# A change to a kernel

A Trainium2 kernel in raw Bass. Each change is traced through the code before it is run; then its result is given, and at the end why.

## The inputs

From the reference program:

~~~python
D_MODEL = 1024
BATCH = 1
SEQ = 256
DEPTH = 1
D_MIX = D_MODEL
N_MIXERS = 4
GROUP_W = D_MIX // N_MIXERS
HEAD_DIM = 64
N_HEADS_GROUP = GROUP_W // HEAD_DIM
QK_SCALE = HEAD_DIM ** -0.5
POOL_WINDOWS = (2, 4, 8, 16)
POOL_CH = GROUP_W // len(POOL_WINDOWS)
MAX_WINDOW = 16
RWKV_DECAY_LORA = 64
RWKV_A_LORA = 64
RWKV_GATE_LORA = 128
RWKV_COLS = 3 * GROUP_W + RWKV_DECAY_LORA + RWKV_A_LORA + RWKV_GATE_LORA
RWKV_GN_EPS = 64e-5
GLA_GATE_LORA = 16
GLA_GATE_TAU = 16.0
GLA_COLS = 4 * GROUP_W + GLA_GATE_LORA
CHUNK = 64
D_IN = GROUP_W + 4 * GROUP_W + RWKV_COLS + GLA_COLS
D_FF = 2816
NORM_EPS = 1e-6
GATE_FLOOR = 1e-30
DEPTH_2 = 2
GRID_W = 64
NA_HEADS = 16
NA_HEAD_DIM = D_MODEL // NA_HEADS
NA_WIN_H = 8
NA_WIN_W = 16
MLA_HEADS = 16
MLA_Q_LORA = D_MODEL // 4
MLA_KV_LORA = D_MODEL // 8
MLA_NOPE = 64
MLA_ROPE = 32
MLA_V = 64
ROPE_THETA = 10000.0
Q_BLOCK = 128
FFN_DIM = 2816
N_EXPERTS = 8
TOP_K = 2
EXPERT_DIM = 1792
_drawn_inputs = setup_inputs
def setup_inputs(seed=0):
    out = dict(first_inputs(seed))
    for name, value in second_inputs(seed + 1).items():
        if name != "x":
            out[name + "_2"] = value
    return out
def setup_inputs(seed=0):
    import zlib
    import numpy as np
    out = dict(_drawn_inputs(seed))
    spreads = {}
    factors = {'pool_b': 6.183,
     'rwkv_k_k': 3.78,
     'rwkv_ln_b': 8.0,
     'na_rpb_2': 4.934,
     'mla_q_norm_2': 8.0,
     'mla_kv_norm_2': 8.0,
     'final_norm_2': 5.563}
    for name, (base, spread) in spreads.items():
        noise = np.random.default_rng([zlib.crc32(name.encode()), seed]).standard_normal(out[name].shape)
        drawn = base * np.exp(spread * noise) if base else spread * noise
        out[name] = __import__('jax').numpy.asarray(drawn.astype(out[name].dtype))
    for name, factor in factors.items():
        out[name] = (out[name] * factor).astype(out[name].dtype)
    return out
~~~

## The kernel

This version passes the check below. Parts that the changes do not touch are left out, as marked.

~~~python
from contextlib import ExitStack
import numpy as np
import concourse.bass as bass
from concourse import mybir
F32 = mybir.dt.float32
F32R = mybir.dt.float32r
BF16 = mybir.dt.bfloat16
U32 = mybir.dt.uint32
ALU = mybir.AluOpType
ACT = mybir.ActivationFunctionType
AX_X = mybir.AxisListType.X
P = 128
T = 256
D = 1024
KT = D // P
NB = T // P
CW = 256
CHUNK = KT * CW
FFN_UNITS = 2816 // CW
EXPERTS = 8
EXPERT_UNITS = 1792 // CW
G = 256
GT = G // P
HD = 64
# ... lines 25 to 27 left out
MIX_TILES = 26
GLA_LORA = 16
ADA_W = 384
ADA_UNITS = 2 * 6 * D // ADA_W
MODS = 6 * KT
AH = 16
# ... lines 34 to 36 left out
QL, ROPE, QH = 256, 32, 96
# ... lines 38 to 40 left out
VECTORS = [
# ... lines 42 to 47 left out
NVEC = sum(n for _, n in VECTORS)
VEC = {}
for _name, _n in VECTORS:
    VEC[_name] = sum(VECTORS[i][1] for i in range(len(VEC)))
def shape_constants():
# ... lines 53 to 89 left out
    def pack(parts):
        at, where = 0, {}
# ... lines 92 to 96 left out
class Lane:
    def __init__(self, sem):
        self.sem, self.n, self.queue, self.seen = sem, 0, [], {}
    def mark(self):
        return (self.sem, self.n)
    def wait(self, *marks):
        for m in marks:
            if m is None:
                continue
            sem, value = m
            if value > 0 and self.seen.get(sem.name, 0) < value:
                self.seen[sem.name] = value
                self.queue.append(lambda e, s=sem, v=value: e.wait_ge(s, v))
    def step(self, make, *after):
        self.wait(*after)
        self.n += 1
        self.queue.append(lambda e: make(e).then_inc(self.sem, 1))
        return self.mark()
    def plain(self, make):
        self.queue.append(make)
    def loop(self, first, end, body):
        def run(e):
            with e.Fori(first, end) as i:
                body(e, i)
# ... lines 121 to 124 left out
def build_program(nc, a, out):
    (_, MAIN), (_, ATT) = shape_constants()
    stack = ExitStack()
    with stack:
        def sb(name, shape, dt=F32, ctx=stack):
            return ctx.enter_context(nc.sbuf_tensor("sb_" + name, shape, dt))
        def sem(name):
            return stack.enter_context(nc.semaphore(name))
        bank = [stack.enter_context(nc.psum_tensor(f"bank{i}", [P, 512], F32)) for i in range(8)]
        pe, act, dve, pool, sp = (Lane(sem("done_" + n)) for n in ("pe", "act", "dve", "pool", "sp"))
# ... lines 135 to 138 left out
        xn = sb("xn", [P, KT, T])
        xhi = sb("xhi", [P, KT, T], F32R)
        xlo = sb("xlo", [P, KT, T], F32R)
# ... lines 142 to 145 left out
        ada_raw = sb("ada_raw", [P, KT, ADA_W])
# ... lines 147 to 150 left out
        vec = sb("vec", [P, NVEC])
        rstd = sb("rstd", [P, 2, T])
        zero = sb("zero", [P, 512], BF16)
        def C(name, p0=0, p1=P):
            at, n = MAIN[name]
            return cst[p0:p1, at:at + n]
        def V(name, i=0, p0=0, p1=P):
            return vec[p0:p1, VEC[name] + i:VEC[name] + i + 1]
        ident, ones = C("ident"), C("ones")
        def dma(lane, dst, src, name, *after):
            s = sem("in_" + name)
            lane.wait(*after)
            lane.queue.append(lambda e: e.dma_start(dst, src).then_inc(s, 16))
            return (s, 16)
        def meet():
            marks = [l.mark() for l in (pe, act, dve, pool)]
            for l in (pe, act, dve, pool):
                l.wait(*marks)
            return marks
        got_x = dma(act, x[:, :, :], a["x"], "x")
        got_vec = dma(act, vec[:, :], a["vec"], "vec")
        got_cst = dma(act, cst[:, :], a["cst"], "cst")
        for l in (pe, act, dve, pool):
            l.wait(got_vec, got_cst)
        m_zero = pool.step(lambda e: e.memset(zero[:, :], 0.0))
        m_cact = act.step(lambda e: e.activation(cact[:, :], vec[:, VEC["c_2"]:VEC["c_2"] + KT], ACT.Silu), got_vec)
        dve.wait(m_cact)
        pe.wait(m_zero)
        s_raw = [sem(f"raw_landed{s}") for s in range(3)]
        s_hi = [sem(f"high_ready{s}") for s in range(3)]
        s_lo = [sem(f"low_ready{s}") for s in range(3)]
        s_used = [sem(f"weights_used{s}") for s in range(3)]
        uses = [0, 0, 0]
        for s in range(3):
            pe.plain(lambda e, s=s: e.sem_inc(s_used[s], 1))
            act.plain(lambda e, s=s: e.sem_inc(s_hi[s], 1))
            dve.plain(lambda e, s=s: e.sem_inc(s_lo[s], 1))
        def load(e, s, n, src):
            e.wait_ge(s_lo[s], n + 1)
            e.dma_start(raw[s][:, :], src).then_inc(s_raw[s], 16)
        def high(e, s, n):
            e.wait_ge(s_raw[s], 16 * n + 16)
            e.wait_ge(s_used[s], n + 1)
            e.activation(whi[s][:, :], raw[s][:, :], ACT.Copy).then_inc(s_hi[s], 1)
        def low(e, s, n):
            e.wait_ge(s_hi[s], n + 2)
            e.tensor_tensor(wlo[s][:, :], raw[s][:, :], whi[s][:, :], ALU.subtract).then_inc(s_lo[s], 1)
        def product(e, dst, w, x_parts, first, last, skip=False):
            (wh, wl), (xh, xl) = w, x_parts
            e.matmul(dst, wh, xh, start=first, stop=False, skip_group_check=skip)
            e.matmul(dst, wh, xl, start=False, stop=False, skip_group_check=skip)
            return e.matmul(dst, wl, xh, start=False, stop=last, skip_group_check=skip)
# ... lines 203 to 214 stand in the diff
        def inv_root(dst, src, scale, eps, *after):
# ... lines 216 to 239 stand in the diff
        for l, s in ((pe, s_adr), (dve, s_ada), (act, s_silu), (dve, s_mult), (dve, s_hlo)):
            l.plain(lambda e, s=s: e.sem_inc(s, 1))
# ... lines 242 to 260 stand in the diff
                e.wait_ge(s_used[C_], b0[C_] + j + 1)
                e.activation(hhi[:, :, :], h[:, :, :], ACT.Copy).then_inc(s_hhi, 1)
            def a_silu(e, j):
                e.wait_ge(s_used[A_], b0[A_] + j + 2)
                e.wait_ge(s_mult, u0 + j + 1)
                e.activation(sil[:, :, :], GATE[:, :], ACT.Silu).then_inc(s_silu, 1)
            def v_hlo(e, j):
                e.wait_ge(s_hhi, u0 + j + 1)
                e.tensor_tensor(hlo[:, :, :], h[:, :, :], hhi[:, :, :], ALU.subtract).then_inc(s_hlo, 1)
            def v_mult(e, j):
                e.wait_ge(s_used[B_], b0[B_] + j + 2)
                e.wait_ge(s_hlo, u0 + j + 1)
                e.wait_ge(s_silu, u0 + j + 2)
                if weight is None:
                    e.tensor_tensor(h[:, :, :], sil[:, :, :], UP[:, :], ALU.mult).then_inc(s_mult, 1)
                else:
                    e.tensor_tensor(h[:, :, :], sil[:, :, :], UP[:, :], ALU.mult).then_inc(s_ctmp, 1)
                    e.wait_ge(s_ctmp, j + 1)
                    e.tensor_tensor(h[:, :, :], h[:, :, :], weight(j), ALU.mult).then_inc(s_mult, 1)
            def v_ada(e, j):
                e.wait_ge(s_ada_raw, 16 * (ada_first + j) + 16)
                e.wait_ge(s_adr, ada_first + j + 1)
                c0 = (ada_first + j) * (KT - 1)
                e.tensor_scalar(ada_acc[:, :], ada_raw[:, 0, :], cact[:, 0:1], None, ALU.mult).then_inc(s_chain, 1)
                for k in range(1, KT):
                    e.wait_ge(s_chain, c0 + k)
                    e.scalar_tensor_tensor(ada_acc[:, :], ada_raw[:, k, :], cact[:, k:k + 1], ada_acc[:, :],
                                           ALU.mult, ALU.add).then_inc(s_ada if k == KT - 1 else s_chain, 1)
            def p_ada(e, j):
                e.wait_ge(s_ada, ada_first + j + 2)
                for i in range(ADA_W // P):
# ... lines 292 to 302 stand in the diff
            def p_down(e, j):
                e.wait_ge(s_lo[C_], b0[C_] + j + 2)
                e.wait_ge(s_hlo, u0 + j + 2)
                for m in range(KT):
                    for k in range(2):
                        l = product(e, bank[m // 2][:, (m % 2) * T:(m % 2 + 1) * T],
                                    wtile(C_, k * D + m * P), (hhi[:, k, :], hlo[:, k, :]),
# ... lines 310 to 316 stand in the diff
                a_silu(e, j)
                if more:
                    high(e, A_, b0[A_] + j + 1)
                    high(e, B_, b0[B_] + j + 1)
            def dve_body(e, j, more=True):
                v_hlo(e, j - 1)
                low(e, C_, b0[C_] + j - 1)
                if has_ada(j):
                    v_ada(e, j)
                if more:
                    low(e, A_, b0[A_] + j + 1)
                v_mult(e, j)
                if more:
                    low(e, B_, b0[B_] + j + 1)
            def pe_body(e, j):
                p_gate(e, j, A_, GATE, s_silu)
                p_gate(e, j, B_, UP, s_mult)
# ... lines 334 to 343 stand in the diff
                if j == 0:
                    act.plain(lambda e: a_silu(e, 0))
            act.loop(1, n - 1, act_body)
            act.plain(lambda e: act_body(e, n - 1, False))
            act.plain(lambda e: a_hhi(e, n - 1))
            act.plain(lambda e: high(e, C_, b0[C_] + n - 1))
            dve.plain(lambda e: low(e, A_, b0[A_]))
            dve.plain(lambda e: low(e, B_, b0[B_]))
            if has_ada(0):
                dve.plain(lambda e: v_ada(e, 0))
            dve.plain(lambda e: low(e, A_, b0[A_] + 1))
            dve.plain(lambda e: v_mult(e, 0))
            dve.plain(lambda e: low(e, B_, b0[B_] + 1))
            dve.loop(1, n - 1, dve_body)
# ... lines 358 to 368 stand in the diff
            pe.loop(1, n - 1, pe_body)
            pe.plain(lambda e: pe_body(e, n - 1))
            pe.plain(lambda e: p_down(e, n - 1))
            for b in range(4):
# ... lines 373 to 379 stand in the diff
                nth = uses[s]
                uses[s] += 1
                sp.plain(lambda e, s=s, nth=nth, c=c: load(e, s, nth, w[c]))
# ... lines 383 to 392 stand in the diff
                                            k == 0, k == KT - 1)
                            else:
                                o = dst[:, m * CW:(m + 1) * CW]
                                wh, wl = (z[s][:, k * CW:(k + 1) * CW] for z in (whi, wlo))
                                xh, xl = (z[:, k, m * P:(m + 1) * P] for z in (xhi, xlo))
                                l = product(e, o, (xh, xl), (wh, wl), k == 0, k == KT - 1)
                    l.then_inc(s_used[s], 1)
                pe.plain(run)
                done.append((s_used[s], nth + 2))
                if c >= 2:
                    marks.append(evac(c - 2, bank[4 + (c - 2) % 3], done[c - 2]))
            for c in range(max(n - 2, 0), n):
# ... lines 405 to 423 stand in the diff
                    if gate is None:
                        r = dve.step(lambda e, k=k, src=src: e.tensor_tensor(x[:, k, :], src, x[:, k, :], ALU.add), m)
                    else:
                        r = dve.step(lambda e, k=k, src=src: e.scalar_tensor_tensor(
                            x[:, k, :], src, gate(k), x[:, k, :], ALU.mult, ALU.add), m)
# ... lines 429 to 451 stand in the diff
            return mt
# ... lines 453 to 481 stand in the diff
                def run(e, lane=lane):
                    for item in lane.queue:
                        item(e)
                attach(run)
def token_mixer(env, m_in):
    a, sb, bank, pe, act, dve, pool = (env[n] for n in ("a", "sb", "bank", "pe", "act", "dve", "pool"))
    C, V, ident, ones, dma, meet = (env[n] for n in ("C", "V", "ident", "ones", "dma", "meet"))
    linear, square_sum, inv_root, rstd, y = (env[n] for n in ("linear", "square_sum", "inv_root", "rstd", "xn"))
    with ExitStack() as outer:
        meet()
        p = sb("p", [P, MIX_TILES, T], ctx=outer)
# ... lines 493 to 501 left out
        w_lora = [dma(act, lora[0:64, 0, :], a["rwkv_w2"], "rwkv_w2", m_z),
                  dma(act, lora[64:128, 1, :], a["rwkv_a2"], "rwkv_a2", m_z),
                  dma(act, g2[:, :], a["rwkv_g2"], "rwkv_g2"),
                  dma(act, gw2[:, :], a["gla_w2"], "gla_w2"),
                  dma(act, wga[:, :, :], a["w_in_ga"], "w_in_ga")]
        w_pool = [dma(act, wp[i % 2 * 64:i % 2 * 64 + 64, i // 2, i % 2 * 64:i % 2 * 64 + 64],
                      a["pool_w"][i], f"pool_w{i}", m_zp) for i in range(4)]
        def evac(c, b, m):
            dst = p[:, 2 * c:2 * c + 2, :]
            src = b[:, :].rearrange("p (k t) -> p k t", k=2)
# ... lines 512 to 521 stand in the diff
        for l in (pe, act, dve, pool):
            l.wait(*ready, *w_lora, *w_pool)
        def TT(lane, o, i0, i1, op, *after):
            return lane.step(lambda e: e.tensor_tensor(o, i0, i1, op), *after)
        def TS(lane, o, i0, s1, s2, op0, op1, *after):
            if op1 is None:
                return lane.step(lambda e: e.tensor_scalar(o, i0, s1, None, op0), *after)
            return lane.step(lambda e: e.tensor_scalar(o, i0, s1, s2, op0, op1), *after)
        def STT(o, i0, s, i1, op0, op1, *after):
            return dve.step(lambda e: e.scalar_tensor_tensor(o, i0, s, i1, op0, op1), *after)
        def AC(o, i, f, *after, bias=None, scale=None):
            kw = {}
            if bias is not None:
                kw["bias"] = bias
            if scale is not None:
                kw["scale"] = scale
            return act.step(lambda e: e.activation(o, i, f, **kw), *after)
        def MM(o, l, r, start, stop, *after):
            return pe.step(lambda e: e.matmul(o, l, r, start=start, stop=stop), *after)
        def to_tokens(src, dst, b, *after):
            for i in range(GT):
                for blk in range(NB):
                    o = bank[b][:, blk * T + i * P:blk * T + (i + 1) * P]
                    m = pe.step(lambda e, o=o, i=i, blk=blk: e.transpose(o, src[:, i, blk * P:(blk + 1) * P], ident),
                                *after)
# ... lines 547 to 573 left out
        def gated_attention(q, k, g, vt, dst, *after):
            with ExitStack() as c2:
# ... lines 576 to 589 left out
                for n, w in enumerate(levels):
                    e_, pair = ex[n % 2], n % 2
                    if w:
# ... lines 593 to 601 left out
                        wait = (m4, m5)
                    else:
                        kk_, qq_, wait = kf, qf, tuple(after)
                    for hh in range(MH):
                        hp, ti = hh % 2 * HD, hh // 2 * T
                        bk = bank[2 * pair + hh % 2]
                        if w < P:
                            for blk in range(NB):
                                o = bk[:, (hh // 2) * T + blk * P:(hh // 2) * T + (blk + 1) * P]
                                mm = MM(o, kk_[hp:hp + HD, ti + blk * P:ti + (blk + 1) * P],
                                        qq_[hp:hp + HD, ti + blk * P:ti + (blk + 1) * P], True, True,
                                        *wait, m_cp[pair])
                        else:
                            o = bk[:, (hh // 2) * P:(hh // 2 + 1) * P]
                            mm = MM(o, kk_[hp:hp + HD, ti:ti + P], qq_[hp:hp + HD, ti + P:ti + 2 * P],
                                    True, True, *wait, m_cp[pair])
# ... lines 618 to 643 left out
        dve.wait(pool.step(lambda e: e.memset(unit[:, :], 1.0)))
        gate = sb("gate", [P, GT, T], ctx=outer)
# ... lines 646 to 656 left out
        m1 = dve.step(lambda e: e.reciprocal(lbs[:, 2:4], lbs[:, 0:2]), m0)
        m1 = TT(dve, lbs[:, 0:2], lbs[:, 0:2], lbs[:, 2:4], ALU.mult, m1)
        m1 = TT(dve, lbs[:, 4:6], lbs[:, 0:2], lbs[:, 0:2], ALU.subtract, m1)
# ... lines 660 to 666 left out
        m1 = TS(dve, gate[:, :, :], hf, 1e-30, None, ALU.max, None, mf)
# ... lines 668 to 700 left out
        with ExitStack() as c3:
# ... lines 702 to 724 left out
            for i in range(GT):
                mc = dve.step(lambda e, i=i: e.tensor_tensor_scan(cum[:, i, :], C("chunkkeep"), gate[:, i, :], 0.0,
# ... lines 727 to 765 left out
            mt = [to_tokens(qr[:, :, 0, :], kkt[:, :, :], 3, mq1),
# ... lines 767 to 776 left out
            mc_ = sb("mc", [P, NCH, HD], ctx=c3)
# ... lines 778 to 784 left out
            for ti in range(GT):
# ... lines 786 to 788 left out
                for n, (hh, blk) in enumerate(probs):
                    if n == 2:
                        pe.wait(m[-1])
# ... lines 792 to 814 left out
                for w in (2, 4, 8, 16, 32):
                    if w == 2:
                        ml = TT(pool, akt[:, :, :], abt[:, :, :], bc4(C("level2")), ALU.mult, m_abt, mz)
                    for n in range(4):
                        mx = MM(bank[0][:, n * P:(n + 1) * P], akt[:, n, :], inv[:, n, :], True, True, ml, m_i, m_abt)
                    if w < 32:
                        ml = TT(pool, akt[:, :, :], abt[:, :, :], bc4(C(f"level{2 * w}")), ALU.mult, mx)
                    mx = AC(xx[:, :, :], b3(0), ACT.Copy, mx, m_it)
# ... lines 823 to 842 left out
                for c in (0, 2, 1):
                    if c == 1:
                        pe.wait(m2)
# ... lines 846 to 854 left out
                for c in range(NCH - 1):
                    for hh in range(2):
                        e0 = c * RCHUNK + RCHUNK - 1
                        m3_ = STT(mc_[hs(hh), c, :], C("ident")[hs(hh), hh * HD:(hh + 1) * HD],
                                  wi[hs(hh), ti, e0:e0 + 1], bank[3][hs(hh), c * HD:(c + 1) * HD],
                                  ALU.mult, ALU.add, m1)
                ms_ = dve.step(lambda e: e.tensor_copy(
                    st[:, 1:, :], bank[4][:, 0:(NCH - 1) * HD].rearrange("p (c v) -> p c v", v=HD)), m2)
                for c in (1, 2):
# ... lines 864 to 866 left out
                    ms_ = TT(dve, st[:, c + 1, :], bank[0][:, c * HD:(c + 1) * HD], st[:, c + 1, :], ALU.add, mm_)
# ... lines 868 to 871 left out
                m1 = AC(oo[:, ti, :], bank[2][:, 0:T], ACT.Copy, mo_)
                m2 = TT(dve, oo[:, ti, RCHUNK:], bank[6][:, RCHUNK:T], oo[:, ti, RCHUNK:], ALU.add, m1, mm_)
# ... lines 874 to 876 left out
            m1 = STT(oo[:, :, :], bank[0][:, :].rearrange("p (k t) -> p k t", k=2), -1.0 / HD, oo[:, :, :],
                     ALU.mult, ALU.add, m1)
            mr = head_rstd(rstd[:, :, :], oo[:, :, :], 1.0 / HD, 64e-5, m1)
            for i in range(GT):
                m1 = STT(oo[:, i, :], oo[:, i, :], V("rwkv_ln_w", i), rstd[:, i, :], ALU.mult, ALU.mult, mr)
                m1 = STT(oo[:, i, :], oo[:, i, :], V("rwkv_ln_b", i), r[:, i, :], ALU.add, ALU.add, m1)
                m_rwkv = TT(dve, r[:, i, :], oo[:, i, :], y[:, 4 + i, :], ALU.mult, m1)
            meet()
# ... lines 885 to 893 stand in the diff
def attend(env, ctx, tag, scores, values, scale, bias, m_ready, order=None):
    sb, bank, pe, act, dve, pool = (env[n] for n in ("sb", "bank", "pe", "act", "dve", "pool"))
    ident, y = env["ident"], env["xn"]
    s = [env["h"], env["sil"], sb(f"s2_{tag}", [P, NB, T], ctx=ctx)]
    pt = [env["rstd"], sb(f"pt_{tag}", [P, NB, T], ctx=ctx)]
    mx = sb(f"mx_{tag}", [P, AH, 4], ctx=ctx)
    m_exp, m_nrm, m_pv, m_tr, m_out = {}, {}, {}, {}, {}
    m_sread, m_tread = {}, {}
    def softmax(i):
# ... lines 903 to 906 left out
        if bias is not None:
            for q in range(NB):
                m1 = dve.step(lambda e, q=q: e.tensor_tensor_reduce(
                    sb_[:, q, :], bk[:, q * T:(q + 1) * T], bias[:, q, i, :], 1.0, -3e38, ALU.add, ALU.max,
                    mx[:, i, q:q + 1]), m, m_tr.get(i - 3))
            src = sb_[:, :, :]
        else:
            src = bk[:, :].rearrange("p (q t) -> p q t", q=NB)
            m1 = dve.step(lambda e: e.reduce_max(mx[:, i, 0:2], src, AX_X), m)
        m1 = dve.step(lambda e: e.tensor_scalar(mx[:, i, 0:2], mx[:, i, 0:2], -scale, None, ALU.mult), m1)
        m_sread[i] = m1
        for q in range(NB):
            m2 = act.step(lambda e, q=q: e.activation(sb_[:, q, :], src[:, q, :], ACT.Exp, bias=mx[:, i, q:q + 1],
                                                      scale=scale, accum_out=mx[:, i, 2 + q:3 + q]),
                          m1, m_tr.get(i - 3))
        if bias is None:
            m_sread[i] = m2
        m3 = dve.step(lambda e: e.reciprocal(mx[:, i, 2:4], mx[:, i, 2:4]), m2)
        for q in range(NB):
            m3 = pool.step(lambda e, q=q: e.tensor_scalar(sb_[:, q, :], sb_[:, q, :], mx[:, i, 2 + q:3 + q], None,
# ... lines 927 to 938 left out
    def weigh(i):
        hp, bk = i % 2 * HD, bank[4 + i // 2 % 2]
        for kb in range(NB):
            m = pe.step(lambda e, kb=kb: e.matmul(bk[hp:hp + HD, 0:T], values(i, kb), pt[i % 2][:, kb, :],
                                                  start=kb == 0, stop=kb == NB - 1), m_tread[i], m_out.get(i // 2 - 2))
        m_pv[i] = m
        if i % 2:
            dst, src = y[:, i // 2, :], bk[:, 0:T]
            if order is not None:
                dst, src = order(dst), src.rearrange("p (r c) -> p r c", c=GRID)
            m_out[i // 2] = act.step(lambda e: e.activation(dst, src, ACT.Copy), m)
    for i in range(AH + 2):
        if i < AH:
            softmax(i)
        if 0 <= i - 1 < AH:
# ... lines 954 to 960 stand in the diff
    assert ROWS <= WIN_H
    (_, _), (_, att) = shape_constants()
    with ExitStack() as ctx:
        marks = meet()
        q = sb("na_q", [P, 8, T], ctx=ctx)
        k = sb("na_k", [P, 8, T], ctx=ctx)
        v = sb("na_v", [P, NB, D], ctx=ctx)
        bias = sb("na_bias", [P, NB, AH, ROWS, GRID], ctx=ctx)
# ... lines 969 to 972 left out
        for qr in range(ROWS):
            for kr in range(ROWS):
                src = bass.AP(tensor=rpb.tensor, offset=rpb.offset + (WIN_H - 1 + kr - qr) * width,
                              ap=[[1, GRID], [(2 * WIN_H - 1) * width, AH], [1, GRID]])
                got.append(dma(act, bias[qr % 2 * GRID:(qr % 2 + 1) * GRID, qr // 2, :, kr, :], src,
                               f"bias{qr}{kr}", *marks))
        at = att["window"][0]
        got.append(dma(act, win[:, :], a["att"][:, at:at + GRID], "window", *marks))
        for b in range(NB):
            for j in range(AH):
                m_b = pool.step(lambda e, b=b, j=j: e.tensor_tensor(
                    bias[:, b, j], bias[:, b, j],
                    win[:, :].rearrange("p (r c) -> p r c", r=1).broadcast_to([P, ROWS, GRID]), ALU.add), *got)
        def evac_qk(c, b, m):
            dst = (q if c < 4 else k)[:, 2 * (c % 4):2 * (c % 4) + 2, :]
            src = b[:, :].rearrange("p (k t) -> p k t", k=2)
            if c < 4:
                dst, src = backwards(dst.rearrange("p k (r c) -> p (k r) c", c=GRID)), \
                    src.rearrange("p k (r c) -> p (k r) c", c=GRID)
            return dve.step(lambda e: e.tensor_scalar(dst, src, QK_SCALE if c < 4 else 1.0, None, ALU.mult), m)
# ... lines 993 to 1000 stand in the diff
            return q[hp:hp + HD, i // 2, qb * P:(qb + 1) * P], k[hp:hp + HD, i // 2, :]
        m = attend(env, ctx, "na", scores, lambda i, kb: v[:, kb, i * HD:(i + 1) * HD], 1.0,
# ... lines 1003 to 1011 stand in the diff
    square_sum, inv_root, rstd = (env[n] for n in ("square_sum", "inv_root", "rstd"))
    (_, _), (_, att) = shape_constants()
    with ExitStack() as ctx:
        marks = meet()
        tab = sb("tab", [P, sum(n for _, n in att.values())], ctx=ctx)
        wukv = sb("wukv", [P, AH * 2 * HD], ctx=ctx)
# ... lines 1018 to 1020 left out
        wuq = env["ada_raw"][:, :, :].rearrange("p k n -> p (k n)").rearrange("p (k n) -> p k n", k=2)
        got = [dma(act, tab[:, :], a["att"], "tab", *marks), dma(act, wuq, a["mla_uq"], "uq", *marks),
               dma(act, wukv[:, :], a["mla_ukv"], "ukv", *marks)]
        def A(name, n=None, p0=0, p1=P):
            at, w = att[name]
            return tab[p0:p1, at:at + (n or w)]
        rp = slice(HD, QH)
        with ExitStack() as c1:
            wd = sb("wd", [P, KT, QL + P + ROPE], ctx=c1)
            gd = dma(act, wd[:, :, :], a["mla_down"], "down", *marks)
            outs = [(bank[0][:, 0:T], 0, P), (bank[0][:, T:2 * T], P, P), (bank[1][:, 0:T], 2 * P, P),
                    (bank[2][0:ROPE, 0:T], 3 * P, ROPE)]
# ... lines 1033 to 1039 stand in the diff
            m3 = dve.step(lambda e: e.tensor_copy(kr[0:ROPE, :], bank[2][0:ROPE, 0:T]), m)
            meet()
        for l in (pe, dve, act, pool):
            l.wait(*got)
        ms = square_sum(lambda k_: lat[:, k_, :], 2, bank[3][:, 0:T], m1)
        mr = inv_root(rstd[:, 0, :], bank[3][:, 0:T], 1.0 / QL, EPS, ms)
        for i in range(2):
            m_cq = dve.step(lambda e, i=i: e.scalar_tensor_tensor(lat[:, i, :], lat[:, i, :], V("mla_q_norm_2", i),
                                                                  rstd[:, 0, :], ALU.mult, ALU.mult), mr)
        ms = square_sum(lambda k_: lat[:, 2, :], 1, bank[3][:, T:2 * T], m2, mr)
        mr = inv_root(rstd[:, 1, :], bank[3][:, T:2 * T], 1.0 / P, EPS, ms)
        m_ckv = dve.step(lambda e: e.scalar_tensor_tensor(lat[:, 2, :], lat[:, 2, :], V("mla_kv_norm_2"),
                                                          rstd[:, 1, :], ALU.mult, ALU.mult), mr)
        q = sb("mla_q", [P, AH, T], ctx=ctx)
        k = sb("mla_k", [P, AH, T], ctx=ctx)
# ... lines 1055 to 1057 left out
        m1 = dve.step(lambda e: e.tensor_tensor(kr[rp, :], bank[2][rp, 0:T], A("cos", None, HD, QH), ALU.mult), m)
        m2 = dve.step(lambda e: e.tensor_tensor(k[rp, 0, :], bank[2][rp, T:2 * T], A("sin", None, HD, QH), ALU.mult), m)
        m1 = dve.step(lambda e: e.tensor_tensor(kr[rp, :], kr[rp, :], k[rp, 0, :], ALU.add), m1, m2)
        m_kr = pool.step(lambda e: e.tensor_copy(k[rp, :, :], kr[rp, :].rearrange("p (n t) -> p n t", n=1)
                                                 .broadcast_to([ROPE, AH, T])), m1)
# ... lines 1063 to 1076 left out
        for i in range(AH // 2):
# ... lines 1078 to 1082 left out
            mk_[i] = act.step(lambda e, i=i, kb=kb: e.activation(
                k[0:HD, 2 * i:2 * i + 2, :], kb[0:HD, :].rearrange("p (h t) -> p h t", h=2), ACT.Copy), m)
# ... lines 1085 to 1091 left out
            mq_[i] = act.step(lambda e, qs=qs, qb=qb: e.activation(
                qs[0:QH], qb[0:QH, :].rearrange("p (h t) -> p h t", h=2), ACT.Copy), m)
            m = pe.step(lambda e, qs=qs, tb=tb: e.matmul(tb[0:QH, :], A("turn", QH, 0, QH), qs[0:QH],
                                                         start=True, stop=True), mq_[i], mt_.get(i - 2))
            two = lambda z: z.rearrange("p (n t) -> p n t", n=1).broadcast_to([ROPE, 2, T])
            m1 = pool.step(lambda e, qs=qs: e.tensor_tensor(qs[rp], qs[rp], two(A("cos", None, HD, QH)), ALU.mult), m)
            m2 = dve.step(lambda e, tb=tb, i=i: e.tensor_tensor(
                env["h"][rp, :, :], tb[rp, :].rearrange("p (h t) -> p h t", h=2), two(A("sin", None, HD, QH)),
                ALU.mult), m, mt_.get(i - 1))
            mt_[i] = dve.step(lambda e, qs=qs: e.tensor_tensor(qs[rp], qs[rp], env["h"][rp, :, :], ALU.add), m1, m2)
        meet()
# ... lines 1103 to 1111 stand in the diff
    E = EXPERTS
    marks = meet()
    comb = sb("comb", [P, E, T], ctx=ctx)
    wr = sb("wr", [P, KT, E], ctx=ctx)
    pr = sb("pr", [P, NB, E], ctx=ctx)
    st = sb("rst", [P, NB], ctx=ctx)
    gt = sb("rgt", [P, NB, E, E], ctx=ctx)
    eq = sb("req", [P, NB, E, E], ctx=ctx)
    got = dma(act, wr[:, :, :], a["router"], "router", *marks)
    for b in range(NB):
        for k in range(KT):
            m = pe.step(lambda e, b=b, k=k: e.matmul(bank[0][:, b * E:(b + 1) * E], xn[:, k, b * P:(b + 1) * P],
                                                     wr[:, k, :], start=k == 0, stop=k == KT - 1), got, m_in)
    m = dve.step(lambda e: e.tensor_copy(pr[:, :, :], bank[0][:, 0:NB * E].rearrange("p (b e) -> p b e", b=NB)), m)
    wide = lambda z: z.rearrange("p (b n) -> p b n", n=1).broadcast_to([P, NB, E])
    def TT(o, i0, i1, op, *after):
        return dve.step(lambda e: e.tensor_tensor(o, i0, i1, op), *after)
    m = dve.step(lambda e: e.reduce_max(st[:, :], pr[:, :, :], AX_X), m)
    m = TT(pr[:, :, :], pr[:, :, :], wide(st[:, :]), ALU.subtract, m)
# ... lines 1131 to 1136 left out
    for b in range(NB):
        other = pr[:, b, :].rearrange("p (n j) -> p n j", n=1).broadcast_to([P, E, E])
        own = pr[:, b, :].rearrange("p (j n) -> p j n", n=1).broadcast_to([P, E, E])
        m1 = TT(gt[:, b], other, own, ALU.is_gt, m)
        m2 = TT(eq[:, b], other, own, ALU.is_equal, m)
        m2 = TT(eq[:, b], eq[:, b], C("earlier").rearrange("p (e j) -> p e j", e=E), ALU.mult, m2)
# ... lines 1143 to 1145 left out
        ml = TT(pr[:, b, :], pr[:, b, :], eq[:, b, 0, :], ALU.mult, m5)
    m = normalise(ml)
    for i in range(E):
        bk = bank[1 + i // 2 % 4]
        for b in range(NB):
            mm = pe.step(lambda e, i=i, b=b, bk=bk: e.matmul(
                bk[:, (i % 2) * T + b * P:(i % 2) * T + (b + 1) * P],
                pr[:, b, i:i + 1].broadcast_to([P, P]), ident, start=True, stop=True), m)
        if i % 2:
            mc = dve.step(lambda e, i=i, bk=bk: e.tensor_copy(
# ... lines 1156 to 1164 left out
def layout(inp):
    g = {k: np.asarray(v) for k, v in inp.items()}
    (main, _), (att, _) = shape_constants()
    tiles = lambda w: w.reshape(-1, P, w.shape[-1]).transpose(1, 0, 2)
    vec = np.concatenate([g[n].reshape(-1, P).T for n, _ in VECTORS], axis=1)
    w_in = g["w_in"][0]
    qkv = g["na_w_qkv_2"][0]
    ada = g["w_ada_2"].reshape(2, KT, P, 6 * D // ADA_W, ADA_W).transpose(0, 3, 2, 1, 4)
# ... lines 1173 to 1180 left out
        "w_in": column_chunks(w_in[:, :MIX_TILES * P]), "w_in_ga": tiles(w_in[:, MIX_TILES * P:]),
# ... lines 1182 to 1189 left out
        "router": tiles(g["moe_w_router_2"][0]),
# ... lines 1191 to 1203 left out
~~~

## The check

Each version is built for the chip and then run in the instruction-level simulator with its race detector on. The run must end, and the outputs must be finite and agree with the reference within bounds. A version can fail by a data race, a semaphore race, a deadlock, NaN or inf, wrong values, a read of memory that it has not written, or a refusal by the build. The simulator fills memory that was never written with NaN and refuses most reads of bytes that still belong to an earlier tile.

## Change 1, to the kernel above

~~~diff
--- before.py
+++ after.py
@@ -203,12 +203,11 @@
         def wtile(s, at):
             return whi[s][:, at:at + P], wlo[s][:, at:at + P]
         def square_sum(src, tiles, dst, *after):
-            last = None
+            marks = []
             for k in range(tiles):
+                mine = (after[k],) if len(after) == tiles else after
                 m = act.step(lambda e, k=k: e.activation(sil[:, k % 2, :], src(k), ACT.Square),
-                             *after, pe.mark() if k < 2 else marks[k - 2])
-                if k == 0:
-                    marks = []
+                             *mine, marks[k - 2] if k >= 2 else None)
                 marks.append(pe.step(lambda e, k=k: e.matmul(dst, ones, sil[:, k % 2, :],
                                                              start=k == 0, stop=k == tiles - 1), m))
             return marks[-1]
@@ -216,24 +215,30 @@
             m = dve.step(lambda e: e.tensor_scalar(dst, src, scale, eps, ALU.mult, ALU.add), *after)
             m = act.step(lambda e: e.activation(dst, dst, ACT.Sqrt), m)
             return dve.step(lambda e: e.reciprocal(dst, dst), m)
-        def norm(gain, shift, *after):
+        def norm(gain, shift, after, *also):
+            act.wait(*also)
+            dve.wait(*also)
             m = square_sum(lambda k: x[:, k, :], KT, bank[6][:, 0:T], *after)
             m_r = inv_root(rstd[:, 0, :], bank[6][:, 0:T], 1.0 / D, EPS, m)
+            parts = []
             for k in range(KT):
                 m = dve.step(lambda e, k=k: e.scalar_tensor_tensor(
                     xn[:, k, :], x[:, k, :], gain(k), rstd[:, 0, :], ALU.mult, ALU.mult), m_r)
                 if shift is not None:
                     m = dve.step(lambda e, k=k: e.tensor_scalar_add(xn[:, k, :], xn[:, k, :], shift(k)), m)
                 m = act.step(lambda e, k=k: e.activation(xhi[:, k, :], xn[:, k, :], ACT.Copy), m)
-                m = dve.step(lambda e, k=k: e.tensor_tensor(xlo[:, k, :], xn[:, k, :], xhi[:, k, :],
-                                                            ALU.subtract), m)
-            return m
+                parts.append(dve.step(lambda e, k=k: e.tensor_tensor(
+                    xlo[:, k, :], xn[:, k, :], xhi[:, k, :], ALU.subtract), m))
+            return parts
         def split_xn(m):
-            for k in range(0, KT, 4):
-                mh = act.step(lambda e, k=k: e.activation(xhi[:, k:k + 4, :], xn[:, k:k + 4, :], ACT.Copy), m)
-                ml = dve.step(lambda e, k=k: e.tensor_tensor(xlo[:, k:k + 4, :], xn[:, k:k + 4, :],
-                                                             xhi[:, k:k + 4, :], ALU.subtract), mh)
-            return ml
+            parts = []
+            for k in range(0, KT, 2):
+                mh = act.step(lambda e, k=k: e.activation(xhi[:, k:k + 2, :], xn[:, k:k + 2, :], ACT.Copy),
+                              m[k] if isinstance(m, list) else m)
+                ml = dve.step(lambda e, k=k: e.tensor_tensor(xlo[:, k:k + 2, :], xn[:, k:k + 2, :],
+                                                             xhi[:, k:k + 2, :], ALU.subtract), mh)
+                parts += [ml, ml]
+            return parts
         s_silu, s_mult, s_hhi, s_hlo = sem("silu_done"), sem("mult_done"), sem("h_high"), sem("h_low")
         s_ada_raw, s_ada, s_chain, s_adr = sem("ada_landed"), sem("ada_partial"), sem("ada_chain"), sem("ada_summed")
         s_ctmp = sem("h_before_weighting")
@@ -242,19 +247,20 @@
         units_before = [0]
         GATE, UP, MODP = bank[4], bank[5], bank[7]
         A_, B_, C_ = 0, 1, 2
-        def ffn(w, n, ada_first, ada_n, weight, ready, ada_after=None):
+        def ffn(w, n, ada_first, ada_n, weight, parts, free, ada_after=None):
             u0 = units_before[0]
             units_before[0] += n
             b0 = list(uses)
             for s in range(3):
                 uses[s] += n
             has_ada = lambda j: ada_n > 0 and (not isinstance(j, int) or j < ada_n)
-            def sp_unit(e, j):
+            def sp_in(e, j):
                 load(e, A_, b0[A_] + j, w[j, 0])
                 load(e, B_, b0[B_] + j, w[j, 1])
-                if has_ada(j):
-                    e.wait_ge(s_ada, ada_first + j + 1)
-                    e.dma_start(ada_raw[:, :, :], a["ada"][ada_first + j]).then_inc(s_ada_raw, 16)
+            def sp_ada(e, j):
+                e.wait_ge(s_ada, ada_first + j + 1)
+                e.dma_start(ada_raw[:, :, :], a["ada"][ada_first + j]).then_inc(s_ada_raw, 16)
+            def sp_down(e, j):
                 load(e, C_, b0[C_] + j, w[j, 2])
             def a_hhi(e, j):
                 e.wait_ge(s_mult, u0 + j + 2)
@@ -292,11 +298,13 @@
                     l = e.matmul(MODP[:, bass.ds((ada_first + j) * (ADA_W // P) + i, 1)],
                                  ada_acc[:, i * P:(i + 1) * P], ones[:, 0:1], start=True, stop=True)
                 l.then_inc(s_adr, 1)
-            def p_gate(e, j, s, dst, free_sem):
+            def p_gate(e, j, s, dst, free_sem, parts=None):
                 e.wait_ge(s_lo[s], b0[s] + j + 2)
                 e.wait_ge(free_sem, u0 + j + 1)
                 for m in range(CW // P):
                     for k in range(KT):
+                        if parts is not None and m == 0:
+                            e.wait_ge(*parts[k])
                         l = product(e, dst[:, m * T:(m + 1) * T], wtile(s, k * CW + m * P),
                                     (xhi[:, k, :], xlo[:, k, :]), k == 0, k == KT - 1)
                 l.then_inc(s_used[s], 1)
@@ -310,7 +318,10 @@
                                     False, False, skip=True)
                 l.then_inc(s_used[C_], 1)
             def sp_body(e, j):
-                sp_unit(e, j)
+                sp_in(e, j + 1)
+                if has_ada(j):
+                    sp_ada(e, j)
+                sp_down(e, j)
             def act_body(e, j, more=True):
                 a_hhi(e, j - 1)
                 high(e, C_, b0[C_] + j - 1)
@@ -334,10 +345,16 @@
                 p_down(e, j - 1)
                 if has_ada(j):
                     p_ada(e, j)
+            sp.plain(lambda e: sp_in(e, 0))
+            sp.plain(lambda e: sp_in(e, 1))
             sp.wait(ada_after)
-            sp.plain(lambda e: sp_unit(e, 0))
+            if has_ada(0):
+                sp.plain(lambda e: sp_ada(e, 0))
+            sp.plain(lambda e: sp_down(e, 0))
             sp.loop(1, n - 1, sp_body)
-            sp.plain(lambda e: sp_unit(e, n - 1))
+            if has_ada(n - 1):
+                sp.plain(lambda e: sp_ada(e, n - 1))
+            sp.plain(lambda e: sp_down(e, n - 1))
             for j in (0, 1):
                 act.plain(lambda e, j=j: high(e, A_, b0[A_] + j))
                 act.plain(lambda e, j=j: high(e, B_, b0[B_] + j))
@@ -358,11 +375,11 @@
             dve.plain(lambda e: dve_body(e, n - 1, False))
             dve.plain(lambda e: v_hlo(e, n - 1))
             dve.plain(lambda e: low(e, C_, b0[C_] + n - 1))
-            pe.wait(*ready)
+            pe.wait(*free)
             for b in range(4):
                 pe.plain(lambda e, b=b: e.matmul(bank[b][:, :], zero[:, 0:P], zero[:, :], start=True, stop=False,
                                                  skip_group_check=True))
-            pe.plain(lambda e: p_gate(e, 0, A_, GATE, s_silu))
+            pe.plain(lambda e: p_gate(e, 0, A_, GATE, s_silu, parts))
             pe.plain(lambda e: p_gate(e, 0, B_, UP, s_mult))
             if has_ada(0):
                 pe.plain(lambda e: p_ada(e, 0))
@@ -373,7 +390,7 @@
                 m = pe.step(lambda e, b=b: e.matmul(bank[b][:, :], zero[:, 0:P], zero[:, :], start=False,
                                                     stop=True, skip_group_check=True))
             return m
-        def linear(w, n, operand, evac, ready, form="channels"):
+        def linear(w, n, evac, parts, form="channels"):
             marks, done = [], []
             for c in range(n):
                 s = c % 3
@@ -383,10 +400,12 @@
                 act.plain(lambda e, s=s, nth=nth: high(e, s, nth))
                 dve.plain(lambda e, s=s, nth=nth: low(e, s, nth))
                 dst = bank[4 + s]
-                pe.wait(*ready, (s_lo[s], nth + 2), marks[c - 3] if c >= 3 else None)
-                def run(e, s=s, dst=dst):
+                pe.wait((s_lo[s], nth + 2), marks[c - 3] if c >= 3 else None)
+                def run(e, s=s, dst=dst, c=c):
                     for m in range(2):
                         for k in range(KT):
+                            if c == 0 and m == 0:
+                                e.wait_ge(*parts[k])
                             if form == "channels":
                                 o = dst[:, m * T:(m + 1) * T]
                                 l = product(e, o, wtile(s, k * CW + m * P), (xhi[:, k, :], xlo[:, k, :]),
@@ -405,19 +424,19 @@
                 marks.append(evac(c, bank[4 + c % 3], done[c]))
             return marks
         def add_half(m):
+            r = []
             for b in range(4):
-                r = dve.step(lambda e, b=b: e.scalar_tensor_tensor(
+                r += 2 * [dve.step(lambda e, b=b: e.scalar_tensor_tensor(
                     x[:, 2 * b:2 * b + 2, :], bank[b][:, :].rearrange("p (k t) -> p k t", k=2), 0.5,
-                    x[:, 2 * b:2 * b + 2, :], ALU.mult, ALU.add), m)
+                    x[:, 2 * b:2 * b + 2, :], ALU.mult, ALU.add), m)]
             return r
         def add_gated(gate, m):
-            for k in range(KT):
-                r = dve.step(lambda e, k=k: e.scalar_tensor_tensor(
-                    x[:, k, :], bank[k // 2][:, (k % 2) * T:(k % 2 + 1) * T], gate(k), x[:, k, :],
-                    ALU.mult, ALU.add), m)
-            return r
+            return [dve.step(lambda e, k=k: e.scalar_tensor_tensor(
+                x[:, k, :], bank[k // 2][:, (k % 2) * T:(k % 2 + 1) * T], gate(k), x[:, k, :],
+                ALU.mult, ALU.add), m) for k in range(KT)]
         def add_chunks(gate):
             def evac(c, b, m):
+                r = None
                 for i in range(2):
                     k = 2 * c + i
                     src = b[:, i * T:(i + 1) * T]
@@ -429,23 +448,23 @@
                 return r
             return evac
         env = dict(locals())
-        m = norm(lambda k: V("norm_ffn1", k), None, got_x)
-        m = ffn(a["ffn1"], FFN_UNITS, 0, FFN_UNITS, None, [m])
-        m = add_half(m)
-        m = norm(lambda k: V("norm_mix", k), None, m)
-        m = token_mixer(env, m)
-        m = norm(lambda k: V("norm_ffn2", k), None, m)
-        m = ffn(a["ffn2"], FFN_UNITS, FFN_UNITS, FFN_UNITS, None, [m], m)
-        m = add_half(m)
-        mm = square_sum(lambda k: x[:, k, :], KT, bank[6][:, 0:T], m)
+        m = norm(lambda k: V("norm_ffn1", k), None, [got_x])
+        m = ffn(a["ffn1"], FFN_UNITS, 0, FFN_UNITS, None, m, [])
+        mx = add_half(m)
+        m = norm(lambda k: V("norm_mix", k), None, mx)
+        mx = token_mixer(env, m)
+        m = norm(lambda k: V("norm_ffn2", k), None, mx)
+        m = ffn(a["ffn2"], FFN_UNITS, FFN_UNITS, FFN_UNITS, None, m, [], mx[-1])
+        mx = add_half(m)
+        mm = square_sum(lambda k: x[:, k, :], KT, bank[6][:, 0:T], *mx)
         mm = inv_root(rstd[:, 0, :], bank[6][:, 0:T], 1.0 / D, EPS, mm)
-        for k in range(KT):
-            m = dve.step(lambda e, k=k: e.scalar_tensor_tensor(x[:, k, :], x[:, k, :], V("norm_final", k),
-                                                               rstd[:, 0, :], ALU.mult, ALU.mult), mm)
+        mx = [dve.step(lambda e, k=k: e.scalar_tensor_tensor(x[:, k, :], x[:, k, :], V("norm_final", k),
+                                                             rstd[:, 0, :], ALU.mult, ALU.mult), mm)
+              for k in range(KT)]
         def take_mod(layer, pieces):
+            b = VEC["b_ada_2"] + layer * MODS
             mt = dve.step(lambda e: e.tensor_tensor(mod[:, layer, :], MODP[:, layer * MODS:(layer + 1) * MODS],
-                                                    vec[:, VEC["b_ada_2"] + layer * MODS:VEC["b_ada_2"] + (layer + 1) * MODS],
-                                                    ALU.add), (s_adr, pieces + 1))
+                                                    vec[:, b:b + MODS], ALU.add), (s_adr, pieces + 1))
             for part in (1, 4):
                 sl = mod[:, layer, part * KT:(part + 1) * KT]
                 mt = dve.step(lambda e, sl=sl: e.tensor_scalar_add(sl, sl, 1.0), mt)
@@ -453,29 +472,31 @@
         def M(layer, part):
             return lambda k: mod[:, layer, part * KT + k:part * KT + k + 1]
         mt = take_mod(0, 2 * FFN_UNITS)
-        m = norm(M(0, 1), M(0, 0), m, mt)
-        m = neighbourhood(env, M(0, 2), m)
-        m = norm(M(0, 4), M(0, 3), m)
-        m = ffn(a["ffn3"], FFN_UNITS, 2 * FFN_UNITS, ADA_UNITS - 2 * FFN_UNITS, None, [m])
-        m = add_gated(M(0, 5), m)
+        m = norm(M(0, 1), M(0, 0), mx, mt)
+        mx = neighbourhood(env, M(0, 2), m)
+        m = norm(M(0, 4), M(0, 3), mx)
+        m = ffn(a["ffn3"], FFN_UNITS, 2 * FFN_UNITS, ADA_UNITS - 2 * FFN_UNITS, None, m, [])
+        mx = add_gated(M(0, 5), m)
         mt = take_mod(1, ADA_UNITS)
-        m = norm(M(1, 1), M(1, 0), m, mt)
-        m = latent(env, M(1, 2), m)
-        m = norm(M(1, 4), M(1, 3), m)
+        m = norm(M(1, 1), M(1, 0), mx, mt)
+        mx = latent(env, M(1, 2), m)
+        m = norm(M(1, 4), M(1, 3), mx)
         with ExitStack() as ctx:
-            comb, m = router(env, ctx, m)
+            comb, mc = router(env, ctx, m[-1])
             m = ffn(a["moe"], EXPERTS * EXPERT_UNITS, 0, 0,
                     lambda j: comb[:, bass.ds(j // EXPERT_UNITS, 1), :].broadcast_to([P, 2, T])
                     if not isinstance(j, int) else
-                    comb[:, j // EXPERT_UNITS:j // EXPERT_UNITS + 1, :].broadcast_to([P, 2, T]), [m])
-        m = add_gated(M(1, 5), m)
-        mm = square_sum(lambda k: x[:, k, :], KT, bank[6][:, 0:T], m)
+                    comb[:, j // EXPERT_UNITS:j // EXPERT_UNITS + 1, :].broadcast_to([P, 2, T]), m, [mc])
+        mx = add_gated(M(1, 5), m)
+        mm = square_sum(lambda k: x[:, k, :], KT, bank[6][:, 0:T], *mx)
         mm = inv_root(rstd[:, 0, :], bank[6][:, 0:T], 1.0 / D, EPS, mm)
+        stored = []
         for k in range(KT):
             m = dve.step(lambda e, k=k: e.scalar_tensor_tensor(xn[:, k, :], x[:, k, :], V("final_norm_2", k),
                                                                rstd[:, 0, :], ALU.mult, ALU.mult), mm)
-        stored = dma(sp, out, xn[:, :, :], "stored", m)
-        sp.wait(stored)
+            if k % 4 == 3:
+                stored.append(dma(sp, out[:, k - 3:k + 1, :], xn[:, k - 3:k + 1, :], f"stored{k}", m))
+        sp.wait(*stored)
         with nc.Block() as block:
             for lane, attach in ((sp, block.sync), (act, block.scalar), (dve, block.vector),
                                  (pe, block.tensor), (pool, block.gpsimd)):
@@ -512,10 +533,10 @@
             if c % 2:
                 return act.step(lambda e: e.activation(dst, src, ACT.Copy), m)
             return dve.step(lambda e: e.tensor_copy(dst, src), m)
-        em = linear(a["w_in"], MIX_TILES // 2, None, evac, [m_in])
+        em = linear(a["w_in"], MIX_TILES // 2, evac, m_in)
         for k in range(KT):
             mga = pe.step(lambda e, k=k: e.matmul(bank[3][0:GLA_LORA, 0:T], wga[:, k, :], y[:, k, :],
-                                                  start=k == 0, stop=k == KT - 1), w_lora[4], m_in)
+                                                  start=k == 0, stop=k == KT - 1), w_lora[4], m_in[-1])
         mga = act.step(lambda e: e.activation(ga[:, :], bank[3][0:GLA_LORA, 0:T], ACT.Copy), mga)
         meet()
         ready = list(em) + [mga]
@@ -885,9 +906,9 @@
         for j, t0 in enumerate((0, 2, 10, 18)):
             m = dve.step(lambda e, j=j, t0=t0: e.tensor_copy(y[:, 2 * j:2 * j + 2, :], p[:, t0:t0 + 2, :]))
         m = env["split_xn"](m)
-        m = linear(a["w_out"], 4, None, env["add_chunks"](None), [m])
+        m = linear(a["w_out"], 4, env["add_chunks"](None), m)
         meet()
-    return m[-1]
+    return [z for z in m for _ in range(2)]
 def backwards(ap):
     step, n = ap.ap[-1]
     return bass.AP(tensor=ap.tensor, offset=ap.offset + step * (n - 1), ap=[*ap.ap[:-1], [-step, n]])
@@ -954,7 +975,7 @@
             transposed(i - 1)
         if 0 <= i - 2 < AH:
             weigh(i - 2)
-    return m_out[AH // 2 - 1]
+    return [m_out[i] for i in range(AH // 2)]
 def neighbourhood(env, gate, m_in):
     a, sb, bank, act, dve, pool = (env[n] for n in ("a", "sb", "bank", "act", "dve", "pool"))
     dma, meet, linear = (env[n] for n in ("dma", "meet", "linear"))
@@ -993,8 +1014,8 @@
         def evac_v(c, b, m):
             dst = v[:, :, c * CW:(c + 1) * CW]
             return act.step(lambda e: e.activation(dst, b[:, :].rearrange("p (b n) -> p b n", b=NB), ACT.Copy), m)
-        m1 = linear(a["na_qk"], 8, None, evac_qk, [m_in])
-        m2 = linear(a["na_v"], 4, None, evac_v, [m_in] + m1, form="tokens")
+        m1 = linear(a["na_qk"], 8, evac_qk, m_in)
+        m2 = linear(a["na_v"], 4, evac_v, m_in, form="tokens")
         meet()
         def scores(i, qb):
             hp = i % 2 * HD
@@ -1003,9 +1024,9 @@
                    bias[:, :, :, :, :].rearrange("p b h r c -> p b h (r c)"), [*m1, *m2, m_b],
                    lambda z: backwards(z.rearrange("p (r c) -> p r c", c=GRID)))
         m = env["split_xn"](m)
-        m = linear(a["na_o"], 4, None, env["add_chunks"](gate), [m])
+        m = linear(a["na_o"], 4, env["add_chunks"](gate), m)
         meet()
-    return m[-1]
+    return [z for z in m for _ in range(2)]
 def latent(env, gate, m_in):
     a, sb, bank, pe, act, dve, pool = (env[n] for n in ("a", "sb", "bank", "pe", "act", "dve", "pool"))
     dma, meet, linear, V, y = (env[n] for n in ("dma", "meet", "linear", "V", "xn"))
@@ -1033,7 +1054,7 @@
             for o, at, n in outs:
                 for k_ in range(KT):
                     m = pe.step(lambda e, o=o, at=at, n=n, k_=k_: e.matmul(
-                        o, wd[:, k_, at:at + n], y[:, k_, :], start=k_ == 0, stop=k_ == KT - 1), gd, m_in)
+                        o, wd[:, k_, at:at + n], y[:, k_, :], start=k_ == 0, stop=k_ == KT - 1), gd, m_in[-1])
             m1 = act.step(lambda e: e.activation(lat[:, 0:2, :], bank[0][:, :].rearrange("p (k t) -> p k t", k=2),
                                                  ACT.Copy), m)
             m2 = act.step(lambda e: e.activation(lat[:, 2, :], bank[1][:, 0:T], ACT.Copy), m)
@@ -1103,9 +1124,9 @@
         m = attend(env, ctx, "mla", lambda i, qb: (q[0:QH, i, qb * P:(qb + 1) * P], k[0:QH, i, :]),
                    lambda i, kb: v[:, kb, i * HD:(i + 1) * HD], float(QH) ** -0.5, None, [m_kr, m_v])
         m = env["split_xn"](m)
-        m = linear(a["mla_o"], 4, None, env["add_chunks"](gate), [m])
+        m = linear(a["mla_o"], 4, env["add_chunks"](gate), m)
         meet()
-    return m[-1]
+    return [z for z in m for _ in range(2)]
 def router(env, ctx, m_in):
     a, sb, bank, pe, act, dve = (env[n] for n in ("a", "sb", "bank", "pe", "act", "dve"))
     dma, meet, C, ident, xn = (env[n] for n in ("dma", "meet", "C", "ident", "xn"))
~~~

### Trace

1. Inventory, in diff order.
- `square_sum`: per-tile waits; `pe.mark()` gone for k < 2. Touches `sil`, the PSUM target.
- `norm`: takes a list `after` plus `*also`, returns eight DVE marks. Touches `xn`, `xhi`, `xlo`.
- `split_xn`: four pairs instead of two groups of four; waits `m[k]` when given a list.
- `ffn`: sp work split into `sp_in`, `sp_ada`, `sp_down`; `p_gate` waits `parts[k]`; `free` replaces `ready`.
- `linear`: waits `parts[k]` at c == 0, m == 0; the `ready` wait is gone. Banks 4 to 6.
- - `add_half`, `add_gated`: marks per tile; `add_chunks` only gains `r = None`.
- Main sequence, `take_mod`, and the output stored in two DMAs.
- `token_mixer`, `neighbourhood`, `latent`: doubled marks; `na_v` loses `+ m1`. `attend` returns eight marks.

2. `square_sum`. With eight marks, tile k waits `after[k]`. `add_half` gives b0,b0,b1,b1,..., and update b writes x tiles 2b and 2b+1, so each tile has its own producer. `[got_x]` has length 1 and goes to every tile. In `latent`, `tiles` = 2 with one mark and `tiles` = 1 with `m2, mr` both take the full tuple.

3. Does losing `pe.mark()` expose `sil[:, 0]`? After an ffn, ACT waits `mx[0]`, whose DVE step waits the last closing PE matmul; the last `v_mult` read of `sil` was already met by ACT in `a_hhi(n-1)`, which waits `s_mult >= u0+n+1`. After the attention blocks, `meet()` covers PE. In `latent`, `mr` follows the earlier sum. Slots for k = 2 to 7 wait `marks[k - 2]`.

4. `norm`. k = 7's square waits `after[7]`, its matmul waits that square, and `inv_root` waits the last matmul, so every DVE read of x comes after all updates. `dve.wait(*also)` covers `mod`. `parts[k]` is the subtract mark, which itself waited the ACT copy into `xhi[:, k, :]`, so PE gets both halves.

5. The sp order. Trips: in(0), in(1), ada(0), down(0); j = 1: in(2), ada(1), down(1); j = n-2 = 9: in(10), ada(9), down(9); then ada(10) if any, and down(10). Each load appears once. Can it deadlock? `load(A, 1)` needs `low(A, 0)`, and `load(B, 1)` needs `low(B, 0)`; both precede `v_ada(0)` on DVE. `load(B, 2)` needs `low(B, 1)`, queued before `dve_body(1)`, whose `v_ada(1)` needs the later `sp_ada(1)`. `low(B, 1)` needs `v_mult(0)`, gate and up products of unit 0 and `a_silu(0)`; none needs `sp_ada(1)`. `load(C, 1)` needs `low(C, 0)`, before `v_ada(1)`. No cycle. For ffn3 `ada_n` = 32 - 22 = 10, so j = 1..9 in the loop are legal and j = 10 is skipped.

6. `pe.wait(*free)`. Banks 0 to 3 are zeroed early. Their former readers are behind the function's `meet()` or behind the updates feeding the norm. For the experts `free` = `[mc]`, so router reads of banks 0 to 4 and the writing of `comb` precede.

7. `na_v` without `m1`. `na_qk` chunks 5, 6, 7 use banks 6, 4, 5. Their `evac_qk` steps are on DVE. Is PE's first `na_v` write to bank 4 ordered after them? It waits `(s_lo[0], nth+2)`, incremented by a DVE `low` queued behind evacuations 6 and 7. The DVE queue is strict FIFO and its operations follow one another through the pipeline, so this increment comes behind those reads. Banks 5 and 6 likewise wait later `low` increments. This one holds, resting on DVE order.

8. `attend` now returns `[m_out[i] for i in range(AH // 2)]`, ACT marks for y tiles 0 to 7; y is `xn`. `split_xn` runs k = 0, 2, 4, 6:
`e.activation(xhi[:, k:k + 2, :], xn[:, k:k + 2, :], ACT.Copy)` waiting `m[k]`.
It reads tiles k and k+1 but names only the writer of k. Previously the wait was `m_out[7]`, for everything.

9. Is tile k+1 covered otherwise? `weigh(i)` makes PE wait `m_out.get(i // 2 - 2)`. At i = 14, 15 this is `m_out[5]`, and ACT then waits a PE mark for `m_out[7]`'s own copy. So tiles 0 to 5 are known complete. For k = 6 ACT waits `m_out[6]`; tile 7 is written by `m_out[7]`, last in the attention. Between that write and the k = 6 read stand only the splits for k = 0, 2, 4, whose own waits are on `m_out[0]`, `m_out[2]`, `m_out[4]`, already reached. No wait anywhere on ACT covers `m_out[7]`.

10. Does ACT's own queue close it? The Trainium skill's VectorE page reports that a same-engine read after write is not made safe by queue order, with a ScalarE accumulator result read stale by the next operation; it also says one intervening operation removed the staleness in the measured DVE case. So silicon may well give right data here with three copies between, but no semaphore orders the write's completion before the read. The kernel elsewhere waits on its own engine for such reads: `s_ctmp` between the two multiplies into `h`, `s_chain` in `v_ada`, `m` before `tensor_scalar_add` in `norm`. The pair is unordered in `neighbourhood` first, then again in `latent`.

11. `token_mixer` passes a single DVE mark to `split_xn`, the last of four copies, so all y tiles are covered. Its return doubles four chunk marks, and each chunk's `r` is its second tile's step.

12. Outputs: k = 3 and k = 7 store tiles 0..3 and 4..7 after the DVE mark of the last tile; sp waits both semaphores, each its own. `take_mod` has the same slice, `MODS` wide. `m_in[-1]` in the mixer's `wga` matmul, the latent down product and the router covers all of xn, being the last DVE mark.

13. Weighing. Loads, banks and marks hold. The remaining fault is the ACT read of `xn[:, 7, :]` against `m_out[7]`, where the removed wait on the last mark was the only ordering. Since a race detector judges ordering rather than luck in timing, a data race report on `xn` is the forecast. The uncertainty is whether ACT's own order counts as enough; values would then be right and the version would pass.

Verdict before the run: it fails with a data race (chance of passing: 36 in 100).

### Result

The version failed with a data race.

~~~text
RaceCondition: Single-core race (core 0)
READ(sb_xn) without proper synchronization with prior op WRITE(sb_xn) which is Activation instruction #359, but this READ is only synchronized with Activation instructions through #358.
Prior Instruction I-1055 : ACT Activation wait:S[done_pe]>=638 out=[dt.float32@sb_xn_set+1855:[[2048, 128], [64, 4], [-1, 64]]] in=[dt.float32@bank5_set:[[512, 128], [1, 256]], 0, 1, 0] func=ActivationFunctionType.Copy  update:S[done_act]++1
Current Instruction I-1063 : ACT Activation wait:S[done_act]>=190 out=[dt.float32r@sb_xhi_set+1536:[[2048, 128], [1, 512]]] in=[dt.float32@sb_xn_set+1536:[[2048, 128], [1, 512]], 0, 1, 0] func=ActivationFunctionType.Copy  update:S[done_act]++1
~~~

## Trying a fix

Steps 8 and 9 found this. Instruction #359 writes xn tile 7 (+1855); I-1063 reads two tiles from +1536, waiting done_act>=190, which reaches only #358. The wait must name the pair's later writer, `m[k + 1]`. The shared `split_xn` also mends `latent`.

~~~diff
--- before.py
+++ after.py
@@ -235,5 +235,5 @@
             for k in range(0, KT, 2):
                 mh = act.step(lambda e, k=k: e.activation(xhi[:, k:k + 2, :], xn[:, k:k + 2, :], ACT.Copy),
-                              m[k] if isinstance(m, list) else m)
+                              m[k + 1] if isinstance(m, list) else m)
                 ml = dve.step(lambda e, k=k: e.tensor_tensor(xlo[:, k:k + 2, :], xn[:, k:k + 2, :],
                                                              xhi[:, k:k + 2, :], ALU.subtract), mh)
~~~

The marks rise on one ACT semaphore, so `m[k + 1]` covers both tiles; at k = 6 it is `m_out[7]`. Index 7 is the largest used, eight marks exist, and all precede the splits, so no deadlock or space is added. The DVE subtract follows through `mh`. The remaining risk is a hidden fault in the later ffn3, latent or expert phases, whose waits also changed; their printed orderings appear sound. Chance of passing: 88 in 100.

The patched version passed the check.

The pass confirms that waiting `m[k + 1]` orders both tiles, in `neighbourhood` and, through the shared `split_xn`, in `latent`; the forecast's later phases held too. It does not show what a chip does, since the patched version was not run on one. The patch cures the fault: the k = 6 split now waits for the last copy, as before the change, and the per-pair marks stay.

## Why change 1 failed

The deciding rule, that a same-engine read on ACT must be synchronized with the write of the bytes it reads, comes from the message. Before the change `attend` returned `m_out[AH // 2 - 1]`, so every split waited for the last copy.

The VectorE page of the Trainium skill agrees that queue order does not make such a read safe, but also reports that one intervening DVE operation removed the staleness. Three ACT splits stand between here, so harm on a chip is unclear.

The trace in hindsight. The forecast was right, by the true cause. Steps 8 and 9 decided it: the wait names one writer while the read spans two tiles, and only the last pair lacks cover.

The result settles the doubt of step 13: the checker does not take ACT queue order as enough. Step 7 rested on DVE order for the `na_v` banks; the patched version keeps that code and the check accepts it, which settles nothing about a chip. The same gap in `latent`, named in step 10, was not reached by the failing run; the patched version passes through it with the repair in place.

To carry over. When one final mark is replaced by a list of per-tile marks, compare the tiles that each access spans with the marks it waits on, on the same engine too, and look at the last group, which no later wait covers.
